# A change to a kernel

A Trainium2 kernel in Tile. Each change is traced through the code before it is run; then its result is given, and at the end why.

## The inputs

From the reference program:

~~~python
D_MODEL = 1024
BATCH = 1
SEQ = 1024
DEPTH = 1
N_HEADS = 8
QK_NOPE_DIM = 64
QK_ROPE_DIM = 32
V_HEAD_DIM = 64
Q_LORA_RANK = 384
KV_LORA_RANK = 256
ROPE_BASE = 10000.0
Q_BLOCK = 128
QK_DIM = QK_NOPE_DIM + QK_ROPE_DIM
ATTN_WIDTH = N_HEADS * V_HEAD_DIM
CONV_CHANNELS = 512
CONV_KERNEL = 31
N_GROUPS = 4
EXPERTS_PER_GROUP = 8
TOP_K_IN_GROUP = 2
D_EXPERT = 128
EPS = 1e-6
SPLIT_POINTS = tuple(int(v) for v in np.cumsum([Q_LORA_RANK, KV_LORA_RANK, QK_ROPE_DIM, 2 * CONV_CHANNELS]))
IN_COLS = Q_LORA_RANK + KV_LORA_RANK + QK_ROPE_DIM + 2 * CONV_CHANNELS + 2 * D_MODEL
kernel_name = "hybrid_mla_conformer_hmoe_adaln"
_drawn_inputs = setup_inputs
def setup_inputs(seed: int = 0) -> dict:
    key = jax.random.key(seed)
    ks = iter(jax.random.split(key, 32))
    L, D = DEPTH, D_MODEL
    def nrm(shape, scale):
        return jax.random.normal(next(ks), shape, jnp.float32) * scale
    x = nrm((BATCH, SEQ, D), 1.0)
    c = nrm((BATCH, D), 1.0)
    offsets = jax.random.randint(next(ks), (BATCH, 1), 0, 1024, dtype=jnp.int32)
    positions = offsets + jnp.arange(SEQ, dtype=jnp.int32)[None, :]
    G, E, F = N_GROUPS, EXPERTS_PER_GROUP, D_EXPERT
    return {
        "x": x, "c": c, "positions": positions,
        "ada_w": nrm((L, D, 6 * D), 0.5 * D ** -0.5),
        "ada_b": nrm((L, 6 * D), 0.02),
        "norm1_g": 1.0 + nrm((L, D), 0.02),
        "norm2_g": 1.0 + nrm((L, D), 0.02),
        "w_in": nrm((L, D, IN_COLS), D ** -0.5),
        "q_norm_g": 1.0 + nrm((L, Q_LORA_RANK), 0.02),
        "w_uq": nrm((L, Q_LORA_RANK, N_HEADS * QK_DIM), Q_LORA_RANK ** -0.5),
        "kv_norm_g": 1.0 + nrm((L, KV_LORA_RANK), 0.02),
        "w_ukv": nrm((L, KV_LORA_RANK, N_HEADS * (QK_NOPE_DIM + V_HEAD_DIM)), KV_LORA_RANK ** -0.5),
        "w_o_attn": nrm((L, ATTN_WIDTH, D), ATTN_WIDTH ** -0.5),
        "conv_w": nrm((L, CONV_KERNEL, CONV_CHANNELS), CONV_KERNEL ** -0.5),
        "conv_b": nrm((L, CONV_CHANNELS), 0.02),
        "conv_ln_g": 1.0 + nrm((L, CONV_CHANNELS), 0.02),
        "conv_ln_b": nrm((L, CONV_CHANNELS), 0.02),
        "w_conv_out": nrm((L, CONV_CHANNELS, D), CONV_CHANNELS ** -0.5),
        "w_out": nrm((L, D, D), D ** -0.5),
        "router_group_w": nrm((L, D, G), D ** -0.5),
        "router_group_b": nrm((L, G), 0.01),
        "router_expert_w": nrm((L, D, G * E), D ** -0.5),
        "router_expert_b": nrm((L, G * E), 0.01),
        "expert_w_gate": nrm((L, G, E, D, F), D ** -0.5),
        "expert_w_up": nrm((L, G, E, D, F), D ** -0.5),
        "expert_w_down": nrm((L, G, E, F, D), F ** -0.5),
        "final_norm_g": 1.0 + nrm((D,), 0.02),
    }
def setup_inputs(seed=0):
    import zlib
    import numpy as np
    out = dict(_drawn_inputs(seed))
    spreads = {}
    factors = {'ada_b': 3.121,
     'norm1_g': 8.0,
     'norm2_g': 5.187,
     'q_norm_g': 8.0,
     'w_uq': 2.967,
     'kv_norm_g': 8.0,
     'conv_b': 8.0,
     'conv_ln_g': 8.0,
     'conv_ln_b': 8.0,
     'router_group_b': 8.0,
     'router_expert_b': 8.0,
     'final_norm_g': 2.799}
    for name, (base, spread) in spreads.items():
        noise = np.random.default_rng([zlib.crc32(name.encode()), seed]).standard_normal(out[name].shape)
        drawn = base * np.exp(spread * noise) if base else spread * noise
        out[name] = __import__('jax').numpy.asarray(drawn.astype(out[name].dtype))
    for name, factor in factors.items():
        out[name] = (out[name] * factor).astype(out[name].dtype)
    return out
~~~

## The kernel

This version passes the check below. Parts that the changes do not touch are left out, as marked.

~~~python
import math
from contextlib import ExitStack
from fractions import Fraction
import numpy as np
import concourse.bass as bass
import concourse.tile as tile
from concourse import mybir
from concourse.bass import ds
from concourse.masks import make_identity
from concourse._compat import with_exitstack
F32 = mybir.dt.float32
F32R = mybir.dt.float32r
# ... lines 13 to 16 left out
OP = mybir.AluOpType
# ... lines 18 to 20 left out
P = 128
T = 1024
D = 1024
NT = T // P
KD = D // P
H = 8
DN = 64
DR = 32
DQ = DN + DR
DV = 64
QL = 384
KL = 256
# ... lines 33 to 40 left out
SCALE = DQ ** -0.5
# ... lines 42 to 44 left out
def hybrid_layer(ctx: ExitStack, tc: tile.TileContext, x, c, positions, ada_w, ada_b, norm1_g,
# ... lines 46 to 50 left out
    V, A, G, PE, SY = nc.vector, nc.scalar, nc.gpsimd, nc.tensor, nc.sync
# ... lines 52 to 57 left out
    def open_pool(name, side=None, space=None, bufs=1):
        kw = dict(name=name, bufs=bufs, reuse_waits="tile")
        if side:
            kw["side"] = side
        if space is not None:
            kw["space"] = space
        st = ExitStack()
        return st.enter_context(tc.tile_pool(**kw)), st
    consts, _s = open_pool("consts", "left")
# ... lines 67 to 70 left out
    def bank(name, tag, bufs):
        return psum.tile([P, 512], F32, name=name, tag=tag, bufs=bufs)
# ... lines 73 to 84 left out
    def f32(ap):
        return ap.bitcast(F32)
    def mm3(ps, lh, ll, rh, rl, first, last):
        PE.matmul(ps, lh, rh, start=first, stop=False)
        PE.matmul(ps, lh, rl, start=False, stop=False)
        PE.matmul(ps, ll, rh, start=False, stop=last)
# ... lines 91 to 94 left out
        V.tensor_single_scalar(di, h.bitcast(I32), 1, op=OP.arith_shift_right)
# ... lines 96 to 118 left out
    ident = consts.tile([P, P], F32, name="ident")
# ... lines 120 to 122 left out
    G.iota(iota_i, pattern=[[1, P]], base=0, channel_multiplier=0)
# ... lines 124 to 126 left out
    G.iota(pidx_i, pattern=[[0, 1]], base=0, channel_multiplier=1)
# ... lines 128 to 130 left out
    V.tensor_scalar(tri, iota_f, pidx, None, op0=OP.is_gt)
# ... lines 132 to 152 left out
    def column_vectors():
        pt = ps_tr("pcols")
        PE.transpose(pt[:, :NR], rows[:NR, :], ident[:NR, :NR])
        V.tensor_copy(cols, pt[:, :NR])
    def conv_columns():
        pt = ps_tr("pcw")
# ... lines 159 to 184 left out
        def nearest(dst, src, unit, scale=None):
# ... lines 186 to 210 left out
        V.tensor_tensor(tt, tt, r, op=OP.subtract)
# ... lines 212 to 221 left out
        A.activation(cs_t, c_sb, AF.Tanh, scale=0.5)
        V.scalar_tensor_tensor(cact, cs_t, 1.0, c_sb, op0=OP.add, op1=OP.mult)
# ... lines 224 to 229 left out
        V.tensor_single_scalar(tmp, src, 16, op=OP.arith_shift_right)
        V.tensor_copy(hi, tmp)
        V.tensor_single_scalar(tmp, src, 65535, op=OP.bitwise_and)
# ... lines 233 to 236 left out
        V.tensor_scalar(dst, tmp, 0.0, NEG, op0=OP.is_gt, op1=OP.mult)
# ... lines 238 to 243 left out
        pr = pro.tile([1, 2, NT], F32, name="pos_r")
# ... lines 245 to 259 left out
    hT = [[hpool.tile([P, KD, 512], F32R, name=f"hT{n}{s}") for s in "hl"] for n in range(2)]
# ... lines 261 to 276 left out
    def x_square(t):
        n, i = divmod(t, 4)
        A.activation(hT[n][1][:, 2 * i:2 * i + 2].rearrange("p a b -> p (a b)"), xts[t], AF.Square,
                     accum_out=ms[:, t:t + 1])
# ... lines 281 to 320 left out
    def ada_steps(j, k0, k1):
        acc = ada_accs(j)[0]
        for k in range(k0, k1):
            w, c1 = adaw_[j][k // 4][:, k % 4], cact[:, k:k + 1]
# ... lines 325 to 329 left out
    def ada_pool(j):
        acc = ada_accs(j)[1]
        for k in range(KS, KD):
            w, c1 = adaw_[j][k // 4][:, k % 4], cact[:, k:k + 1]
            to = acc if k == KS else w
            if k in AK:
                A.activation(to, w, AF.Copy, scale=c1)
            else:
                G.tensor_scalar(to, w, c1, 0.0, op0=OP.mult, op1=OP.add)
            if k > KS:
                G.tensor_tensor(acc, acc, w, op=OP.add)
    def ada_products(j):
        yield from ada_steps(j, 0, KS)
        V.tensor_tensor(ada_acc[j][0], ada_acc[j][0], ada_acc[j][1], op=OP.add)
    ada_ps = {}
    def ada_sum(j):
        ada_ps[j] = ps_o(f"pf{j}")
        for b in range(2):
            PE.matmul(ada_ps[j][:, b:b + 1], ada_acc[j][0][:, b], ones_c, start=True, stop=True)
# ... lines 349 to 359 left out
    def ada_block(b):
        acc = sb.tile([P, D], F32, name=f"acc{b}", tag="acc", bufs=1)
        for k in range(KD):
            w = sb.tile([P, D], F32, name=f"aw{b}{k}", tag="aw", bufs=4)
            SY.dma_start(w, adaw[:, k, b])
            if k == 0:
                V.tensor_scalar_mul(acc, w, cact[:, 0:1])
            else:
                V.scalar_tensor_tensor(acc, w, cact[:, k:k + 1], acc, op0=OP.mult, op1=OP.add)
        p = ps_o(f"pa{b}")
        for j in range(KD):
            PE.matmul(p[:, j:j + 1], acc[:, j * P:(j + 1) * P], ones_c, start=True, stop=True)
        V.tensor_tensor(ada[:, 8 * b:8 * b + 8], p[:, :KD],
                        cols[:, R_AB + 8 * b:R_AB + 8 * b + 8], op=OP.add)
    def lo_part(lo, full, hi):
        G.tensor_tensor(lo, full, f32(hi), op=OP.subtract)
    def h_lo(n, k):
        lo_part(hT[n][1][:, k], xn[n, k], hT[n][0][:, k])
    def w_split(w, hi, lo):
        A.copy(hi, w)
# ... lines 380 to 399 left out
    UW = T + CK - 1
    u, cacc = [], []
    for j in range(4):
        ut = cvp.tile([P, UW], F32, name=f"u{j}", tag="cu", bufs=4)
        G.memset(ut[:, :CK - 1], 0.0)
        u.append(ut)
    def glu(j, n, pa, pb):
        th = sa.tile([P, 512], F32, name=f"th{j}{n}", tag="th", bufs=2)
        A.activation(th, pb, AF.Tanh, scale=0.5)
# ... lines 409 to 413 left out
    order_s.enter_context(tc.manual_schedule(engines={mybir.EngineType.SP}))
    order_t = ExitStack()
    order_t.enter_context(tc.manual_schedule())
# ... lines 417 to 446 left out
    def second_half(k):
        p = x_trans(1, k)
        A.activation(xn[1, k], p, AF.Identity, scale=s1[:, k:k + 1], bias=ada[:, k:k + 1])
        A.copy(hT[1][0][:, k], xn[1, k])
# ... lines 451 to 454 left out
    for k in range(1, KD + 1):
# ... lines 456 to 466 left out
        if k == 4:
            streams.append(x_norm(4, 8))
# ... lines 469 to 471 left out
        A.copy(hT[0][0][:, k - 1], xn[0, k - 1])
# ... lines 473 to 497 left out
    def conv_taps(j, k0, k1):
        if k0 == 0:
            cacc.append(cvp.tile([P, UW], F32, name=f"cacc{j}", tag="ca", bufs=4))
        a = cacc[j][:, :T]
        for k in range(k0, k1):
            if k == 0:
                V.tensor_scalar(a, u[j][:, :T], cw[:, j, 0:1], cols[:, R_CB + j:R_CB + j + 1],
                                op0=OP.mult, op1=OP.add)
            else:
                V.scalar_tensor_tensor(a, u[j][:, k:k + T], cw[:, j, k:k + 1], a,
# ... lines 508 to 511 left out
    NL = QL + KL + DR
    sl, sl_s = open_pool("sl", "right")
    wl = []
    for k in range(KD):
        w = sa.tile([P, NL], F32, name=f"wl{k}", tag="raw", bufs=3)
        SY.dma_start(w, w_in2[k * P:(k + 1) * P, :NL])
        hi = sl.tile([P, NL], F32R, name=f"wlh{k}")
        lo = sl.tile([P, NL], F32R, name=f"wll{k}")
        A.copy(hi, w)
        G.tensor_tensor(lo, w, f32(hi), op=OP.subtract)
        wl.append((hi, lo))
    for t in range(NT):
        n, i = divmod(t, 4)
        z = sa.tile([P, NL], F32, name=f"z{t}", tag="th", bufs=2)
        for c0, c1 in ((0, QL), (QL, NL)):
            p = ps_mm(f"pz{t}{c0}")
            for k in range(KD):
                hh, hl = (hT[n][s][:, k, i * P:(i + 1) * P] for s in range(2))
                mm3(p[:, :c1 - c0], hh, hl, wl[k][0][:, c0:c1], wl[k][1][:, c0:c1], k == 0, k == KD - 1)
            A.copy(z[:, c0:c1], p[:, :c1 - c0])
        A.dma_start(lscr[t * P:(t + 1) * P, :], z)
    sl_s.close()
    sb, sb_s = open_pool("sb2", "right")
    s2row = consts.tile([P, 32], F32, name="s2row")
    def ada_rest():
# ... lines 537 to 541 left out
        PE.transpose(p[:32, :P], s2row, ident)
# ... lines 543 to 545 left out
    bst = consts.tile([P, NT, 6], F32, name="bst")
    mv = consts.tile([P, NT, 2], F32, name="mv")
    vv = consts.tile([P, NT], F32, name="vv")
    cs = []
    def conv_stats():
        tokn = [sb.tile([P, CC], F32, name=f"tokn{t}", tag="xn", bufs=8) for t in range(NT)]
        for t in range(NT):
            p = ps_tr(f"cT{t}")
            for j in range(4):
                PE.transpose(p[:, j * P:(j + 1) * P], cacc[j][:, t * P:(t + 1) * P], ident)
            V.bn_stats(bst[:, t], p)
            V.bn_aggr(mv[:, t], bst[:, t])
            A.copy(tokn[t], p)
        V.tensor_copy(vv, mv[:, :, 1])
        rsqrt(rstd, vv, 1.0, EPS)
        for t in range(NT):
            V.tensor_scalar(tokn[t], tokn[t], mv[:, t, 0:1], rstd[:, t:t + 1],
                            op0=OP.subtract, op1=OP.mult)
        for j in range(4):
            ch = cvp.tile([P, T], F32R, name=f"csh{j}", tag="cu", bufs=4)
            cl = cvp.tile([P, T], F32R, name=f"csl{j}", tag="ca", bufs=4)
            cs.append((ch, cl))
        return tokn
    def conv_act(n, tokn):
        for j in range(4):
            ch, cl = cs[j]
            p = ps_tr(f"cB{j}{n}")
            for i in range(4):
                PE.transpose(p[:, i * P:(i + 1) * P], tokn[4 * n + i][:, j * P:(j + 1) * P], ident)
# ... lines 575 to 578 left out
            A.activation(th, xg, AF.Tanh, scale=0.5)
            V.scalar_tensor_tensor(xg, th, 1.0, xg, op0=OP.add, op1=OP.mult)
            sl = slice(n * 512, (n + 1) * 512)
            A.activation(ch[:, sl], xg, AF.Copy, scale=0.5)
            V.scalar_tensor_tensor(cl[:, sl], xg, 0.5, f32(ch[:, sl]), op0=OP.mult, op1=OP.subtract)
    for m in range(16):
        w = w_cols(f"wg{m}", C0 + 2 * CC + m * P)
        for n in range(2):
            p = proj(w, n, f"pg{m}{n}")
            gt = sa.tile([P, 512], F32, name=f"gt{m}{n}", tag="gt", bufs=2)
            A.activation(gt, p, AF.Tanh, scale=0.5)
# ... lines 590 to 599 left out
    sc, sc_s = open_pool("sc", "right")
    lnp, lnp_s = open_pool("lnp", "right")
    sa_s.close()
    hpool_s.close()
    sp, sp_s = open_pool("sp", "left")
    ctx.enter_context(sp_s)
    slot_of = {}
    def slot(name, i, shape, dt=F32):
        pool, n_ = slot_of[i]
        return pool.tile(shape, dt, name=name, tag=n_, bufs=1)
    def add_slots(letter, pool, n_):
        for i in range(n_):
            slot_of[f"{letter}{i}"] = (pool, f"{letter}{i}")
    add_slots("S", sp, 18)
    lp, lp_s = open_pool("lp", "left")
    latT = [[lp.tile([P, 5, 512], F32R, name=f"lat{n}{s}") for s in "hl"] for n in range(2)]
    def rope(eng, dst, src, cosb, sinb, tmp):
# ... lines 617 to 620 left out
        eng.tensor_tensor(dst[:, :NF], a[:, 0], b[:, 1], op=OP.subtract)
        eng.tensor_tensor(dst[:, NF:], a[:, 1], b[:, 0], op=OP.add)
    def lat_small(tg, pool):
        return [pool.tile([P, NT, w], F32, name=f"{tg}{nm}") for nm, w in (("kpe", DR), ("lss", 2), ("lrs", 2))]
    def load_lat(tg, pool, small, alloc, bank_, latT, halves):
        kpe, lss, lrs = small
        for n in halves:
            ln = []
            for i in range(4):
                t = 4 * n + i
                w = alloc(f"{tg}ln{t}")
                SY.dma_start(w, lscr[t * P:(t + 1) * P, :])
                for s, (c0, c1) in enumerate(((0, QL), (QL, QL + KL))):
                    A.activation(latT[n][0][:, i, :c1 - c0], w[:, c0:c1], AF.Square,
                                 scale=(1.0, (QL / KL) ** 0.5)[s], accum_out=lss[:, t, s:s + 1])
                ln.append(w)
            t4 = slice(4 * n, 4 * n + 4)
            rsqrt(lrs[:, t4].rearrange("p t s -> p (t s)"), lss[:, t4].rearrange("p t s -> p (t s)"),
                  1.0 / QL, EPS)
            for i in range(4):
                t = 4 * n + i
                w = ln[i]
                rt = pool.tile([P, 2, 2, NF], F32, name=f"{tg}rt{t}", tag="rt", bufs=2)
                rope(G, kpe[:, t], w[:, QL + KL:], cosT[:, t], sinT[:, t], rt)
                A.activation(w[:, :QL], w[:, :QL], AF.Copy, scale=lrs[:, t, 0:1])
                V.tensor_scalar_mul(w[:, QL:QL + KL], w[:, QL:QL + KL], lrs[:, t, 1:2])
            for cc in range(5):
                p = bank_(f"{tg}lT{n}{cc}")
                for i in range(4):
                    PE.transpose(p[:, i * P:(i + 1) * P], ln[i][:, cc * P:(cc + 1) * P], ident)
                A.copy(latT[n][0][:, cc], p)
                V.tensor_tensor(latT[n][1][:, cc], p, f32(latT[n][0][:, cc]), op=OP.subtract)
    def conv_out(m):
# ... lines 654 to 657 left out
        A.copy(wh, w)
        G.tensor_tensor(wlo, w, f32(wh), op=OP.subtract)
# ... lines 660 to 667 left out
            SY.dma_start(mscr[m][:, sl_], g)
    lsm = lat_small("m", lp)
    kpe = lsm[0]
    for n in range(2):
        conv_out(n)
        load_lat("m", lp, lsm, lambda nm: lnp.tile([P, NL], F32, name=nm, tag="ln", bufs=4), ps_tr, latT, (n,))
    gneg = consts.tile([P, 3], F32, name="gneg")
    V.tensor_scalar_mul(gneg, cols[:, R_QG:R_QG + 3], -1.0)
    wq = []
    for k in range(3):
        w = lnp.tile([P, H // 2, 2, DQ], F32, name=f"wuq{k}", tag="raw", bufs=1)
        SY.dma_start(w.rearrange("p a b d -> p (a b d)"), w_uq[0][k * P:(k + 1) * P, :])
        hi = slot(f"wqh{k}", f"S{10 + 2 * k}", [P, H, P], F32R)
        lo = slot(f"wql{k}", f"S{11 + 2 * k}", [P, H, P], F32R)
        tmp = lnp.tile([P, H // 2, 2, P], F32, name=f"wqt{k}", tag="wt", bufs=1)
        g, gm = cols[:, R_QG + k:R_QG + k + 1], gneg[:, k:k + 1]
        HF = DR // 2
        for par in range(2):
            o_n, o_p = (0, DN) if par == 0 else (DN, 0)
            src_, dst_ = w[:, :, par], tmp[:, :, par]
            A.activation(dst_[:, :, o_n:o_n + DN], src_[:, :, :DN], AF.Copy, scale=g)
            A.activation(dst_[:, :, o_p:o_p + DR], src_[:, :, DN:], AF.Copy, scale=g)
            V.tensor_scalar_mul(dst_[:, :, o_p + DR:o_p + DR + HF], src_[:, :, DN + HF:], gm)
            V.tensor_scalar_mul(dst_[:, :, o_p + DR + HF:o_p + 2 * DR], src_[:, :, DN:DN + HF], g)
        flat = tmp.rearrange("p a b d -> p (a b) d")
        A.copy(hi, flat)
        G.tensor_tensor(lo, flat, f32(hi), op=OP.subtract)
        wq.append((hi, lo))
        conv_out(2 + k)
    wk = [slot(f"wk{s}", f"S{16 + i}", [P, 2, H, DN], F32R) for i, s in enumerate("hl")]
    wv = [slot(f"wv{s}", f"S{6 + i}", [P, 2, H, DV], F32R) for i, s in enumerate("hl")]
    for k in range(2):
        w = lnp.tile([P, H, DN + DV], F32, name=f"wukv{k}", tag="wt", bufs=1)
        SY.dma_start(w.rearrange("p h e -> p (h e)"), w_ukv[0][k * P:(k + 1) * P, :])
        g = cols[:, R_KG + k:R_KG + k + 1]
        for (hi, lo), o in ((wk, 0), (wv, DN)):
            A.activation(hi[:, k], w[:, :, o:o + DN], AF.Copy, scale=g)
            V.scalar_tensor_tensor(lo[:, k], w[:, :, o:o + DN], g, f32(hi[:, k]), op0=OP.mult, op1=OP.subtract)
    tabs = [slot(f"tab{s}", f"S{4 + i}", [P, T]) for i, s in enumerate("eo")]
    for n in range(2):
        tok3 = lnp.tile([P, 4, 3 * DN], F32, name=f"tok3{n}", tag="raw", bufs=1)
        V.memset(tok3, 1.0)
        for i, tb in enumerate((cosT, cosT, sinT, sinT)):
            V.tensor_copy(tok3[:, :, DN + i * NF:DN + (i + 1) * NF], tb[:, 4 * n:4 * n + 4])
        for par in range(2):
            p = ps_tr(f"tb{par}{n}")
            for i in range(4):
                PE.transpose(p[:, i * P:(i + 1) * P], tok3[:, i, par * DN:par * DN + P], ident)
            A.copy(tabs[par][:, n * 512:(n + 1) * 512], p)
    for m in range(5, KD):
        conv_out(m)
    lnp_s.close()
# ... lines 720 to 725 stand in the diff
    HB = 512
    zer = aw.tile([P, HB], BF16, name="zer")
    V.memset(zer, 0.0)
    def pe_rows(par):
        return slice(DN, P) if par == 0 else slice(0, DN)
    def fill_kpe(tg, kpe, tmp, tiles):
        V.tensor_copy(tmp.rearrange("p t (r d) -> p t r d", d=DR),
                      kpe[:, :, None, :].to_broadcast([P, NT, P // DR, DR]))
        for n in range(2):
            p = bank(f"{tg}kp{n}", "up", 2)
            for i in range(4):
                PE.transpose(p[:, i * P:(i + 1) * P], tmp[:, 4 * n + i], ident)
            for par, hi, lo in tiles[n]:
                r = pe_rows(par)
                A.copy(hi[r], p[r])
                V.tensor_tensor(lo[r], p[r], f32(hi[r]), op=OP.subtract)
    def proj_keys(tg, pr, n, latT, pair):
        p = bank(f"{tg}uk{pr}{n}", "up", 2)
        for k in range(2):
            w = [wk[s][:, k, 2 * pr:2 * pr + 2].rearrange("p h e -> p (h e)") for s in range(2)]
            mm3(p, w[0], w[1], latT[n][0][:, 3 + k], latT[n][1][:, 3 + k], k == 0, k == 1)
        for par in range(2):
            r = slice(par * DN, (par + 1) * DN)
            hi, lo = pair[par]
            A.copy(hi[r], p[r])
            V.tensor_tensor(lo[r], p[r], f32(hi[r]), op=OP.subtract)
    def proj_query(tg, h, n, latT, q, v):
        p = bank(f"{tg}uq{h}{n}", "up", 2)
        for k in range(3):
            mm3(p, wq[k][0][:, h], wq[k][1][:, h], latT[n][0][:, k], latT[n][1][:, k], k == 0, k == 2)
# ... lines 756 to 764 stand in the diff
            w = min(HB, L - c0)
            p = bank(f"{nm}S{c0}", "S", 3)
            kh, kl = kT[c0 // HB]
            mm3(p[:, :w], q[0][:, qs], q[1][:, qs], kh[:, :w], kl[:, :w], True, True)
            for a0, a1, mk in mask(c0, c0 + w):
                V.tensor_tensor_reduce(s[:, a0:a1], p[:, a0 - c0:a1 - c0], mk, scale=1.0, scalar=-3.0e38,
                                       op0=OP.add, op1=OP.max, accum_out=m[:, nm_:nm_ + 1])
                nm_ += 1
# ... lines 773 to 779 stand in the diff
            p = bank(f"{nm}pp{b0}", "pp", 2)
            for b in range(b0, b1):
                PE.transpose(p[:, (b - b0) * P:(b - b0 + 1) * P], s[:, b * P:(b + 1) * P], ident)
            A.copy(pT[:, b0 * P:b1 * P], p[:, :(b1 - b0) * P])
    def values(pr, i, nb, pTs, po):
        for b in range(nb):
# ... lines 786 to 817 stand in the diff
        next_query(par, 0)
    Vp = [slot(f"V{i}", f"S{i}", [P, 2, H, DV]) for i in range(4)]
    Vt = [Vp[t // 2][:, t % 2] for t in range(NT)]
    for t in range(NT):
        n, i = divmod(t, 4)
        p = bank(f"uv{t}", "S", 3)
        for k in range(2):
            lh, ll = (latT[n][s][:, 3 + k, i * P:(i + 1) * P] for s in range(2))
            mm3(p, lh, ll, wv[0][:, k].rearrange("p h e -> p (h e)"), wv[1][:, k].rearrange("p h e -> p (h e)"),
                k == 0, k == 1)
# ... lines 828 to 834 stand in the diff
    for pr in range(H // 2):
        for n in range(2):
            u0 = 16 * pr + 8 * n
            if n == 0:
                jobs = [(0, lambda pr=pr: next_query(2 * pr, 1)), (2, lambda pr=pr: proj_keys("m", pr, 1, latT, kb1)),
                        (4, lambda pr=pr: next_query(2 * pr + 1, 1))]
            elif pr + 1 < H // 2:
                jobs = [(0, lambda pr=pr + 1: next_query(2 * pr, 0)),
                        (2, lambda pr=pr + 1: proj_keys("m", pr, 0, latT, kb0[pr % 2])),
                        (4, lambda pr=pr + 1: next_query(2 * pr + 1, 0))]
            else:
                jobs = []
            for d, f in jobs:
# ... lines 848 to 864 stand in the diff
            if 0 <= v < NU:
                transposed(f"u{v}", units[v][2] + 1, *st[v])
            v = u - AV
# ... lines 868 to 882 stand in the diff
    ctx.enter_context(wp_s)
    add_slots("W", wp, 9)
    wov_ = []
    for k in range(4):
        w = slot(f"wp{k}", "W8", [P, D])
        SY.dma_start(w, w_o_attn[0][k * P:(k + 1) * P, :])
        hi = slot(f"wph{k}", f"W{2 * k}", [P, D], F32R)
        lo = slot(f"wpl{k}", f"W{2 * k + 1}", [P, D], F32R)
        A.copy(hi, w)
        G.tensor_tensor(lo, w, f32(hi), op=OP.subtract)
        wov_.append((hi, lo))
    vreg = nc.values_load(vflag[0:1, 0:1], min_val=0, max_val=1)
    with tc.If(vreg > 0):
        fb, fb_s = open_pool("fb", "right")
        def fbig(name, tag, bufs=1, dt=F32):
# ... lines 898 to 911 stand in the diff
            for n in range(2):
                proj_keys("f", pr, n, flat_, fk[n])
            for n in range(2):
# ... lines 915 to 923 stand in the diff
                    pTs = []
                    for par in range(2):
# ... lines 926 to 938 stand in the diff
    xp, xp_s = open_pool("xp", "right")
# ... lines 940 to 954 stand in the diff
        SY.dma_start(t_, bass.AP(tensor=a.tensor, offset=a.offset, ap=[[0, P], [1, D]]))
        return t_
    NR_ = 8 + E
    GP = 8
    rw = xp.tile([P, KD, NR_], F32, name="rw")
    rws = xp.tile([P, KD, NR_], F32, name="rws")
    G.memset(rw, 0.0)
    with nc.allow_non_contiguous_dma(reason="router weights have narrow rows"):
        SY.dma_start(rw[:, :, :NG], router_group_w[0].rearrange("(k p) g -> p k g", p=P))
        SY.dma_start(rw[:, :, GP:], router_expert_w[0].rearrange("(k p) g -> p k g", p=P))
    rb = xp.tile([P, NR_], F32, name="rb")
    V.memset(rb, -3.0e38)
    for ap, a0, n_ in ((router_group_b, 0, NG), (router_expert_b, GP, E)):
        SY.dma_start(rb[:, a0:a0 + n_], bass.AP(tensor=ap.tensor, offset=ap.offset, ap=[[0, P], [1, n_]]))
    V.tensor_tensor(rws, rw, s2row[:, 16:24][:, :, None].to_broadcast([P, KD, NR_]), op=OP.mult)
    shm = slot("shm", "S4", [P, KD, P])
    pcr = bank("pcr", "lg", 1)
    for k in range(KD):
        A.copy(shm[:, k], s2row[:, 8 + k:9 + k].to_broadcast([P, P]))
        PE.matmul(pcr[:, :NR_], shm[:, k], rw[:, k], start=(k == 0), stop=(k == KD - 1))
    V.tensor_tensor(rb, rb, pcr[:, :NR_], op=OP.add)
    gt1b = bc_row("gt1b", "S3", 0)
    wov = []
    def split_wout(k, s_hi, s_lo):
        raw = slot(f"wor{k}", f"S{4 + k % 2}", [P, D])
        SY.dma_start(raw, w_out[0][k * P:(k + 1) * P, :])
        (V if k % 2 else G).tensor_tensor(raw, raw, gt1b, op=OP.mult)
        hi, lo = slot(f"woh{k}", s_hi, [P, D], F32R), slot(f"wol{k}", s_lo, [P, D], F32R)
        A.copy(hi, raw)
        V.tensor_tensor(lo, raw, f32(hi), op=OP.subtract)
        wov.append((hi, lo))
    yT = {}
    for n in range(2):
        for m in range(KD):
            yt = slot(f"y{m}{n}", f"R{8 + m}" if n == 0 else f"S{10 + m}", [P, 2, 512], F32R)
            hi, lo = yT[m, n] = (yt[:, 0], yt[:, 1])
            sl_ = slice(n * 512, (n + 1) * 512)
            gm_ = slot(f"gm{m}{n}", f"S{(8 * n + m) % 3}", [P, 2, 512])
            g = gm_[:, 0]
            SY.dma_start(g, gscr[m][:, sl_])
            SY.dma_start(gm_[:, 1], mscr[m][:, sl_])
            p = bank(f"pm{m}{n}", "mm", 4)
            for k in range(4):
                mm3(p, wov_[k][0][:, m * P:(m + 1) * P], wov_[k][1][:, m * P:(m + 1) * P],
                    aT[k, n][0], aT[k, n][1], k == 0, k == 3)
            V.scalar_tensor_tensor(g, g, 1.0, p, op0=OP.add, op1=OP.mult)
            G.tensor_tensor(g, g, gm_[:, 1], op=OP.add)
            A.activation(hi, g, AF.Copy, scale=0.5)
            V.scalar_tensor_tensor(lo, g, 0.5, f32(hi), op0=OP.mult, op1=OP.subtract)
            if n == 0 and m % 2:
                k = m // 2
                split_wout(k, *((("R16", "R17"), ("R18", "R19"), ("S6", "S7"), ("S8", "S9"))[k]))
        for k in (4, 5) if n == 0 else (6, 7):
            split_wout(k, f"R{2 * k - 8}", f"R{2 * k - 7}")
# ... lines 1009 to 1017 left out
    for t in range(NT):
        for s in range(2):
            G.tensor_scalar(vals[:, t, s, 0:1], pidx, float(t * P + 1), None, op0=OP.add)
    tab = bank("tab", "tab", 1)
    def sm(name, shape, dt=F32):
        return xp.tile([P] + shape, dt, name=name, tag=name, bufs=2)
    cns, route_end = {}, [None, None]
    def route(t, p, rst):
        lg = sm("lg", [NR_])
        V.scalar_tensor_tensor(lg, p, rst, rb, op0=OP.mult, op1=OP.add)
        g8, gi, e8, ei = sm("g8", [8]), sm("gi", [8], U32), sm("e8", [8]), sm("ei", [8], U32)
        V.max(g8, lg[:, :GP])
        V.max_index(gi, g8, lg[:, :GP])
        goh = sm("goh", [NG])
        V.tensor_scalar(goh, iota_f[:, :NG], gi[:, 0:1], None, op0=OP.is_equal)
        pr = sm("pr", [NG, NE])
        V.tensor_tensor(pr, lg[:, GP:].rearrange("p (g e) -> p g e", e=NE),
                        goh[:, :, None].to_broadcast([P, NG, NE]), op=OP.mult)
        es = sm("es", [NE])
# ... lines 1037 to 1039 left out
        oh = sm("oh", [2, NE])
        for s in range(2):
            V.tensor_scalar(oh[:, s], iota_f[:, :NE], ei[:, s:s + 1], None, op0=OP.is_equal)
        V.tensor_tensor(ohs[:, t].rearrange("p s (g e) -> p s g e", e=NE),
                        goh[:, None, :, None].to_broadcast([P, 2, NG, NE]),
                        oh[:, :, None, :].to_broadcast([P, 2, NG, NE]), op=OP.mult)
        cn = sm("cn", [E], BF16)
        V.tensor_tensor(cn, ohs[:, t, 0], ohs[:, t, 1], op=OP.add)
        cns[t] = cn
        sc_ = sm("sc", [4])
        ngm, zg, p2 = (sc_[:, i:i + 1] for i in range(3))
        w1, w2 = vals[:, t, 0, 1:2], vals[:, t, 1, 1:2]
        eg4 = sm("eg4", [NG])
        V.tensor_scalar_mul(ngm, g8[:, 0:1], -1.0)
        A.activation(eg4, lg[:, :NG], AF.Exp, bias=ngm, accum_out=zg)
        route_end[0] = A.activation(p2, e8[:, 0:1], AF.Exp, scale=-1.0, bias=e8[:, 1:2]).ins
        V.scalar_tensor_tensor(w1, p2, 1.0, zg, op0=OP.add, op1=OP.mult)
        V.reciprocal(w1, w1)
        V.tensor_tensor(w2, p2, w1, op=OP.mult)
    def ranks_of(t):
        prk = bank(f"rk{t}", "lg", 1)
        PE.matmul(prk[:, :E], tri, cns[t], start=True, stop=False)
        PE.matmul(prk[:, :E], ones_b, cum, start=False, stop=True)
        V.tensor_tensor(cum, cum, cns[t], op=OP.add)
        for s in range(2):
            jk = sm(f"jk{s}", [E])
            V.scalar_tensor_tensor(jk, ohs[:, t, s], 1.0, prk[:, :E], op0=OP.mult, op1=OP.mult,
                                   accum_out=ranks[:, t, s:s + 1])
    def table_step(pt_, t, iot):
        am = sm("am", [2, P])
        V.tensor_tensor(am, iot[:, None, :].to_broadcast([P, 2, P]),
                        ranks[:, t, :, None].to_broadcast([P, 2, P]), op=OP.is_equal)
        bv = sm("bv", [2, 3, E])
        V.tensor_tensor(bv, ohs[:, t, :, None, :].to_broadcast([P, 2, 3, E]),
                        vals[:, t, :, :, None].to_broadcast([P, 2, 3, E]), op=OP.mult)
        for s in range(2):
            PE.matmul(pt_, am[:, s], bv[:, s].rearrange("p a e -> p (a e)"), start=(t == 0 and s == 0),
                      stop=(t == NT - 1 and s == 1))
    seq = ([f"W{i}" for i in (4, 5, 6, 7, 8, 3, 1, 2)] + [f"R{i}" for i in range(8, 16)]
# ... lines 1079 to 1081 left out
    for j in range(NS, 3 * E):
        seq.append(seq[min((j - NS) * (3 * E - LEAD - 1) // (3 * E - NS - 1), j - LAG)])
    raws = {}
    def load_expert(nm, places, wg_ap, wu_ap, wd_ap, after=()):
        r = [slot(f"r{q}{nm}", places[j], [P, D]) for j, q in enumerate("gud")]
        for j, a in enumerate(after):
# ... lines 1088 to 1093 left out
    def load_e(e, after=None):
# ... lines 1095 to 1105 left out
    def x1_load(t):
        x1s[t] = slot(f"x1_{t}", f"S{(t + 1) % 3}", [P, D])
        x1_in.append(SY.dma_start(x1s[t], x2[t * P:(t + 1) * P, :]).ins)
# ... lines 1109 to 1115 left out
    def trans_half(t, n):
        sl_ = slice(n * 512, (n + 1) * 512)
        if n == 0:
            x1T[t] = slot(f"x1T{t}", ("S5", "W0")[t % 2], [P, D])
        p = bank(f"x1p{t}{n}", "tr", 2)
        for i in range(4):
            k = 4 * n + i
            PE.transpose(p[:, i * P:(i + 1) * P], x1s[t][:, k * P:(k + 1) * P], ident)
        A.copy(x1T[t][:, sl_], p)
        junk = slot(f"junk{t}{n}", "S4", [P, 512])
        A.activation(junk, x1s[t][:, sl_], AF.Square, accum_out=ms2[:, t, n:n + 1])
    def scale_tile(t):
        V.tensor_tensor(ms2[:, t, 0:1], ms2[:, t, 0:1], ms2[:, t, 1:2], op=OP.add)
        c1 = slice(t, t + 1)
        rsqrt(rst2[:, c1], ms2[:, t, 0:1], 1.0 / D, EPS)
        for s in range(2):
            A.copy(vals[:, t, s, 2:3], rst2[:, c1])
    def logits_half(t, n):
        if n == 0:
            lgs[t] = bank(f"lgp{t}", *(("lg", 1) if t < NT - 1 else ("mm", 4)))
        for k in range(4 * n, 4 * n + 4):
            PE.matmul(lgs[t][:, :NR_], x1T[t][:, k * P:(k + 1) * P], rws[:, k], start=(k == 0), stop=(k == KD - 1))
    order = [(t, n, k) for t in range(NT - 2) for n in range(2) for k in range(KD)]
    KH, KM = 2, 4
    MAN = {mybir.EngineType.PE}
# ... lines 1141 to 1145 left out
    for rel, n, f in ((0, 0, lambda t: add_half(t, 0)), (2, 0, lambda t: trans_half(t, 0)),
# ... lines 1147 to 1151 left out
        for t in range(NT):
            events.setdefault(order.index((t, n, KD - 1)) + 1 + rel, []).append((f, t))
# ... lines 1154 to 1156 left out
    with tc.manual_schedule(engines=MAN):
        for i in range(max(events) + 1):
# ... lines 1159 to 1163 left out
            if i < len(order):
                t, n, k = order[i]
                if (t, n) not in pss:
                    pss[t, n] = bank(f"po{t}{n}", "mm", 4)
# ... lines 1168 to 1182 left out
    pc = bank("pcnt", "lg", 1)
    PE.matmul(pc[:, :E], ones_b, cum, start=True, stop=True)
# ... lines 1185 to 1190 left out
    V.tensor_single_scalar(nbk, nbk, 7, op=OP.arith_shift_right)
    psum_s.close()
    psum, psum_s = open_pool("psum4", space=PSUM)
    xgs = [slot(f"xg{i}", f"S{i}", [P, D]) for i in (0, 4, 1, 2)]
    NX = len(xgs)
    gathers = []
    for w in xgs[:NX - 1]:
        G.memset(w, 0.0)
    cnt = [0]
    hids = [consts.tile([P, P], F32, name=f"hid{i}", tag=t) for i, t in enumerate(("cosT", "sinT"))]
    hdr = slot("hdr", "S16", [P, 2, 2, P], F32R)
    def expert(nm, xb, raw, src, wcol, rcol, keep=None):
        i_ = cnt[0]
        cnt[0] += 1
        if i_ == NX - 1:
            with tc.issue_after(gathers[-1]):
                G.memset(xb, 0.0)
        g_ = G.indirect_dma_start(out=xb, out_offset=None, in_=xscr,
                             in_offset=bass.IndirectOffsetOnAxis(ap=src, axis=0),
                             bounds_check=T - 1, oob_is_err=False)
        gathers.append(g_.ins)
        yield
        rg, ru, rd = raw()
        rdh, rdl = (slot(f"rd{s}{nm}", f"R{2 + 2 * (i_ % 2) + j}", [P, D], F32R) for j, s in enumerate("hl"))
        if i_ < 2:
            with tc.issue_after(route_end[0]):
                A.copy(rdh, rd)
            with tc.issue_after(route_end[1]):
                V.tensor_tensor(rdl, rd, f32(rdh), op=OP.subtract)
        else:
            A.copy(rdh, rd)
            V.tensor_tensor(rdl, rd, f32(rdh), op=OP.subtract)
        A.activation(xb, xb, AF.Copy, scale=rcol)
        xT = slot(f"xT{nm}", ("S5", "W0")[i_ % 2], [P, D])
        xv = xb.rearrange("t (p k) -> t k p", k=KD)
        for q in range(2):
            p = bank(f"xp{nm}{q}", "tr", 2)
            for i in range(4):
                k = 4 * q + i
                c, ks = slice(i * P, (i + 1) * P), slice(k * P, (k + 1) * P)
                PE.transpose(p[:, c], xv[:, k, :], ident)
            for i in range(4):
# ... lines 1233 to 1237 left out
                else:
                    A.activation(xT[:, ks], p[:, c], AF.Identity, scale=h2c[:, 0, k:k + 1], bias=h2c[:, 1, k:k + 1])
        yield
        pa = bank(f"pe{nm}", "pe", 2)
        for o, w in ((0, rg), (P, ru)):
            for k in range(KD):
                ks = slice(k * P, (k + 1) * P)
                PE.matmul(pa[:, o:o + P], w[:, ks], xT[:, ks], start=(k == 0), stop=(k == KD - 1))
        hid = hids[i_ % 2]
        hdh, hdl = (hdr[:, i_ % 2, j] for j in range(2))
        A.activation(hid, pa[:, :P], AF.Tanh, scale=0.5)
        V.scalar_tensor_tensor(hid, hid, 1.0, pa[:, :P], op0=OP.add, op1=OP.mult)
        V.tensor_tensor(hid, hid, pa[:, P:2 * P], op=OP.mult)
        A.copy(hdh, hid)
        V.tensor_tensor(hdl, hid, f32(hdh), op=OP.subtract)
        yield
        ob = slot(f"ob{nm}", ("R6", "R7", "S17")[i_ % 3], [P, D])
        for n in range(2):
            sl_ = slice(n * 512, (n + 1) * 512)
            p = bank(f"pd{nm}{n}", "pd", 4)
            mm3(p, hdh, hdl, rdh[:, sl_], rdl[:, sl_], True, True)
            V.scalar_tensor_tensor(ob[:, sl_], p, wcol, gt2b[:, sl_], op0=OP.mult, op1=OP.mult)
            if keep:
                kept_last[0] = A.copy(keep[0][:, sl_], ob[:, sl_]).ins
                V.tensor_tensor(keep[1][:, sl_], ob[:, sl_], f32(keep[0][:, sl_]), op=OP.subtract)
        if keep:
            return
        G.indirect_dma_start(out=yscr, out_offset=bass.IndirectOffsetOnAxis(ap=src, axis=0),
                             in_=ob, in_offset=None, bounds_check=T - 1, oob_is_err=False,
                             compute_op=OP.add)
    last = {}
    for j, w in enumerate(seq[:3 * E]):
# ... lines 1270 to 1274 left out
    def keep_slots(e):
        kept[e] = [slot(f"{nm}{e}", next(free), [P, D], F32R) for nm in ("kh", "kl", "km")]
        at = xp.tile([P, NT], F32, name=f"at{e}", tag="at", bufs=1)
        V.tensor_scalar(at, iota_f[:, :NT], -float(P), srcf[:, e:e + 1], op0=OP.mult, op1=OP.add)
        V.tensor_tensor(kept[e][2].rearrange("p (t q) -> p t q", q=P), iota_f[:, None, :].to_broadcast([P, NT, P]),
                        at[:, :, None].to_broadcast([P, NT, P]), op=OP.is_equal)
# ... lines 1281 to 1295 left out
    gfin = slot("gfin", next(free), [P, D])
# ... lines 1297 to 1299 left out
    r0 = [slot(*a, [P, D]) for a in r0]
    r1 = [slot(f"r1{t}", next(free), [P, D]) for t in range(NT)]
# ... lines 1302 to 1308 left out
    def sum_square(t):
        c = slice(t, t + 1)
        A.activation(r1[t], r0[t], AF.Square, accum_out=ms3[:, c])
        A.activation(rt3[:, c], ms3[:, c], AF.Sqrt, scale=1.0 / D, bias=eps_c)
    def scale_steps(t):
        c = slice(t, t + 1)
        V.tensor_scalar(ms3[:, c], ms3[:, c], -0.5 / D, -0.5 * EPS, op0=OP.mult, op1=OP.add)
        V.reciprocal(rst3[:, c], rt3[:, c])
        V.scalar_tensor_tensor(rt3[:, c], rst3[:, c], ms3[:, c], rst3[:, c], op0=OP.mult, op1=OP.mult)
        V.scalar_tensor_tensor(rst3[:, c], rt3[:, c], 1.5, rst3[:, c], op0=OP.add, op1=OP.mult)
    def pre(t):
        if t in SPLIT:
            G.tensor_tensor(r1[t], r0[t], gfin, op=OP.mult)
    def finish(t):
        if t in SPLIT:
            A.activation(r1[t], r1[t], AF.Copy, scale=rst3[:, t:t + 1])
# ... lines 1325 to 1330 left out
    with tc.manual_schedule(engines={mybir.EngineType.PE}):
        for t in range(NT + 1):
            if t < NT:
                for n in range(2):
                    p = bank(f"pk{t}{n}", "pd", 4)
# ... lines 1336 to 1356 left out
        V.tensor_scalar(iot, iot, float(P), None, op0=OP.add)
# ... lines 1358 to 1371 left out
        V.tensor_scalar(top, top, 0.0, None, op0=OP.is_gt)
        V.tensor_reduce(n_x, top, axis=AX.X, op=OP.add)
# ... lines 1374 to 1401 left out
def kernel(**inputs):
# ... lines 1403 to 1409 left out
    for name in _INS:
        a = _np.ascontiguousarray(inputs[name])
        arrays[f"in_{name}_dram"] = a
        args.append(nc.dram_tensor(f"in_{name}_dram", a.shape, _mybir.dt.from_np(a.dtype), kind="ExternalInput").ap())
    for i, (shape, dtype) in enumerate(_OUTS):
        dt = _mybir.dt.from_np(_np.dtype(dtype))
        args.append(nc.dram_tensor(f"out_{i}_dram", shape, dt, kind="ExternalOutput").ap())
# ... lines 1417 to 1421 left out
~~~

## The check

Each version is built for the chip and then run in the instruction-level simulator with its race detector on. The run must end, and the outputs must be finite and agree with the reference within bounds. A version can fail by a data race, a semaphore race, a deadlock, NaN or inf, wrong values, a read of memory that it has not written, or a refusal by the build. The simulator fills memory that was never written with NaN and refuses most reads of bytes that still belong to an earlier tile. Tile gives a tile its slot at its first write; tiles of one tag take their slots in the order in which the code first writes them, while other ready work may be reordered; a deadlock over slots is found when the kernel is built.

## Change 1, to the kernel above

~~~diff
--- before.py
+++ after.py
@@ -720,6 +720,10 @@
     sc_s.close()
     cvp_s.close()
     pro_s.close()
+    rp0, rp0_s = open_pool("rp0", "right")
+    ctx.enter_context(rp0_s)
+    for i in range(4):
+        slot_of[f"R{i}"] = (rp0, f"R{i}")
     aw, aw_s = open_pool("aw", "right")
     psum_s.close()
     psum, psum_s = open_pool("psum2", space=PSUM)
@@ -756,9 +760,9 @@
         V.tensor_tensor(v, p, tabs[h % 2][:, n * 512:(n + 1) * 512], op=OP.mult)
         A.copy(q[0], v)
         G.tensor_tensor(q[1], v, f32(q[0]), op=OP.subtract)
-    def softmax(nm, i, q, kT, nb, s, mask, rsum):
+    def softmax(nm, i, q, kT, nb, s, mask):
         L = nb * P
-        m = consts.tile([P, 4], F32, name=f"{nm}m", tag="mx", bufs=4)
+        m = consts.tile([P, 5], F32, name=f"{nm}m", tag="mx", bufs=5)
         qs = slice(i % 4 * P, (i % 4 + 1) * P)
         nm_ = 0
         for c0 in range(0, L, HB):
@@ -773,7 +777,10 @@
         if nm_ == 3:
             V.tensor_tensor(m[:, 1:2], m[:, 1:2], m[:, 2:3], op=OP.max)
         V.tensor_scalar(m[:, 3:4], m[:, 0:1], m[:, min(nm_, 2) - 1:min(nm_, 2)], -SCALE, op0=OP.max, op1=OP.mult)
-        A.activation(s[:, :L], s[:, :L], AF.Exp, scale=SCALE, bias=m[:, 3:4], accum_out=rsum)
+        rs = m[:, 4:5]
+        A.activation(s[:, :L], s[:, :L], AF.Exp, scale=SCALE, bias=m[:, 3:4], accum_out=rs)
+        V.reciprocal(rs, rs)
+        G.tensor_scalar(s[:, :L], s[:, :L], rs, 0.0, op0=OP.mult, op1=OP.add)
     def transposed(nm, nb, s, pT):
         for b0 in range(0, nb, 4):
             b1 = min(nb, b0 + 4)
@@ -786,32 +793,35 @@
             for par in range(2):
                 PE.matmul(po[par * DV:(par + 1) * DV, i % 4 * P:(i % 4 + 1) * P], Vt[b][:, 2 * pr + par],
                           pTs[par][:, b * P:(b + 1) * P], start=(b == 0), stop=(b == nb - 1))
-    def head_sums(tg, pr, n):
-        return consts.tile([P, 4, 2], F32, name=f"{tg}rs{pr}{n}", tag="rs", bufs=2)
-    def take(pr, n, po, rs, rb):
+    def take(pr, n, po):
         A.copy(attT[pr][:, n * 512:(n + 1) * 512], po)
-        V.reciprocal(rs, rs)
-        G.tensor_copy(rb.rearrange("p i (h d) -> p i h d", d=DV), rs[:, :, :, None].to_broadcast([P, 4, 2, DV]))
-    def divide(tg, pr, n, rb):
-        p = bank(f"{tg}rT{pr}{n}", "up", 2)
-        for i in range(4):
-            PE.transpose(p[:, i * P:(i + 1) * P], rb[:, i], ident)
-        a = attT[pr][:, n * 512:(n + 1) * 512]
-        V.tensor_tensor(a, a, p, op=OP.mult)
+    def split_att(cc, n):
+        at = aT[cc, n]
+        src_ = attT[cc][:, n * 512:(n + 1) * 512]
+        A.copy(at[0], src_)
+        V.tensor_tensor(at[1], src_, f32(at[0]), op=OP.subtract)
     def causal(i):
         def mask(c0, c1):
             d0 = i * P
             r = [(c0, min(c1, d0), zer[:, :min(c1, d0) - c0])] if d0 > c0 else []
             return r + ([(d0, c1, mdiag[:, i])] if c1 > d0 else [])
         return mask
-    kb0 = [[[aw.tile([P, 512], F32R, name=f"kb{b}{par}{s}") for s in "hl"] for par in range(2)] for b in range(2)]
+    kb0 = [[], []]
+    for par in range(2):
+        w = slot(f"kb0{par}", f"R{par}", [P, 2, 512], F32R)
+        kb0[0].append([w[:, s] for s in range(2)])
+        kb0[1].append([aw.tile([P, 512], F32R, name=f"kb1{par}{s}") for s in "hl"])
     kb1 = [[aw.tile([P, 512], F32R, name=f"kc{par}{s}") for s in "hl"] for par in range(2)]
     kp4 = slot("kp4", "S8", [P, NT, P])
     fill_kpe("m", kpe, kp4, [[(par, *kb0[b][par]) for b in range(2) for par in range(2)],
                              [(par, *kb1[par]) for par in range(2)]])
     qb = {}
     def next_query(h, n):
-        qb[h, n] = [aw.tile([P, 512], F32R, name=f"q{s}{h}{n}", tag=f"q{s}{n}", bufs=2) for s in "hl"]
+        if n:
+            qb[h, n] = [aw.tile([P, 512], F32R, name=f"q{s}{h}", tag=f"q{s}", bufs=2) for s in "hl"]
+        else:
+            w = slot(f"q0{h}", f"R{2 + h % 2}", [P, 2, 512], F32R)
+            qb[h, n] = [w[:, s] for s in range(2)]
         proj_query("m", h, n, latT, qb[h, n], aw.tile([P, 512], F32, name=f"qv{h}{n}", tag="qv", bufs=2))
     proj_keys("m", 0, 0, latT, kb0[0])
     for par in range(2):
@@ -828,7 +838,7 @@
         A.copy(Vt[t].rearrange("p h e -> p (h e)"), p)
     attT = [slot(f"att{i}", f"S{6 + i}", [P, T]) for i in range(4)]
     ORDER = ((3, 0, 2, 1), (7, 4, 6, 5))
-    AT, AV, AD = 3, 5, 8
+    AT, AV = 4, 6
     units = [(pr, n, i, par) for pr in range(H // 2) for n in range(2) for i in ORDER[n] for par in range(2)]
     NU = len(units)
     side = {}
@@ -848,17 +858,20 @@
                 side.setdefault(u0 + d, []).append(f)
     st = {}
     acc = {}
+    aT = {}
+    def early_split():
+        for cc in range(4):
+            at = slot(f"at{cc}0", f"R{cc}", [P, 2, 512], F32R)
+            aT[cc, 0] = (at[:, 0], at[:, 1])
+            split_att(cc, 0)
     with tc.manual_schedule(engines={mybir.EngineType.PE}):
-        for u in range(NU + AD + 1):
+        for u in range(NU + AV):
             if u < NU:
                 pr, n, i, par = units[u]
-                if u % 8 == 0:
-                    acc[pr, n] = [None, head_sums("m", pr, n)]
-                st[u] = (aw.tile([P, T], F32, name=f"s{u}", tag="sm", bufs=4),
+                st[u] = (aw.tile([P, T], F32, name=f"s{u}", tag="sm", bufs=5),
                          aw.tile([P, T], F32, name=f"pT{u}", tag="pt", bufs=4))
                 kT = [kb0[pr % 2][par], kb1[par]]
-                softmax(f"u{u}", i, qb[2 * pr + par, n], kT, i + 1, st[u][0], causal(i),
-                        acc[pr, n][1][:, i % 4, par:par + 1])
+                softmax(f"u{u}", i, qb[2 * pr + par, n], kT, i + 1, st[u][0], causal(i))
                 for f in side.get(u, ()):
                     f()
             v = u - AT
@@ -868,15 +881,12 @@
             if 0 <= v < NU and v % 2:
                 pr, n, i, _ = units[v]
                 if v % 8 == 1:
-                    acc[pr, n][0] = bank(f"mo{pr}{n}", "o", 1)
-                values(pr, i, i + 1, [st[v - 1][1], st[v][1]], acc[pr, n][0])
+                    acc[pr, n] = bank(f"mo{pr}{n}", "o", 1)
+                values(pr, i, i + 1, [st[v - 1][1], st[v][1]], acc[pr, n])
                 if v % 8 == 7:
-                    acc[pr, n].append(aw.tile([P, 4, P], F32, name=f"rb{pr}{n}", tag="rb", bufs=1))
-                    take(pr, n, *acc[pr, n])
-            v = u - AD
-            if 0 <= v < NU and v % 8 == 7:
-                pr, n = units[v][:2]
-                divide("m", pr, n, acc[pr, n][2])
+                    take(pr, n, acc[pr, n])
+                    if (pr, n) == (H // 2 - 1, 0):
+                        early_split()
     aw_s.close()
     lp_s.close()
     wp, wp_s = open_pool("wp", "left")
@@ -898,14 +908,15 @@
             return fb.tile([P, T], dt, name="f" + name, tag=tag, bufs=bufs)
         flat_ = [[fb.tile([P, 5, 512], F32R, name=f"flat{n}{s}") for s in "hl"] for n in range(2)]
         fsm = lat_small("f", fb)
-        load_lat("f", fb, fsm, lambda nm: fb.tile([P, NL], F32, name=nm, tag="k", bufs=4),
+        load_lat("f", fb, fsm, lambda nm: fb.tile([P, NL], F32, name=nm, tag=("s", "pt", "pt", "mk")[int(nm[3:]) % 4],
+                                                  bufs=(1, 2, 2, 1)[int(nm[3:]) % 4]),
                  lambda nm: bank(nm, "up", 2), flat_, range(2))
         pbh, pbl = fbig("bh", "bh"), fbig("bl", "bl")
         pbi, pbt = fbig("bi", "s", 1, I32), fbig("bt", "pt", 2, I32)
         SY.dma_start(pbi, pos_row)
         int_halves(pbh, pbl, pbi, pbt)
-        fk = [[fb.tile([P, 2, 512], F32R, name=f"fk{n}{par}", tag="k", bufs=4) for par in range(2)] for n in range(2)]
-        fk = [[[w[:, s] for s in range(2)] for w in fk[n]] for n in range(2)]
+        fk = [[aT[par, 0] for par in range(2)],
+              [[fb.tile([P, 512], F32R, name=f"fk{par}{s}") for s in "hl"] for par in range(2)]]
         fill_kpe("f", fsm[0], fbig("kp4", "s").rearrange("p (t c) -> p t c", c=P),
                  [[(par, *fk[n][par]) for par in range(2)] for n in range(2)])
         for pr in range(H // 2):
@@ -915,9 +926,9 @@
                 fq = []
                 for par in range(2):
                     h = 2 * pr + par
-                    fq.append([fb.tile([P, 512], F32R, name=f"fq{s}{h}{n}", tag="q" + s, bufs=2) for s in "hl"])
-                    proj_query("f", h, n, flat_, fq[par], fb.tile([P, 512], F32, name=f"fv{h}{n}", tag="rb", bufs=1))
-                po, rs = bank(f"fo{pr}{n}", "o", 1), head_sums("f", pr, n)
+                    fq.append(aT[2 + par, 0])
+                    proj_query("f", h, n, flat_, fq[par], fb.tile([P, 512], F32, name=f"fv{h}{n}", tag="qv", bufs=1))
+                po = bank(f"fo{pr}{n}", "o", 1)
                 for i in range(4 * n, 4 * n + 4):
                     mk = fbig(f"mk{pr}{i}", "mk")
                     later_than(mk, pbh, pbl, i, mk)
@@ -926,13 +937,13 @@
                         nm = f"f{pr}{i}{par}"
                         s = fbig("s" + nm, "s")
                         softmax(nm, i, fq[par], [fk[c][par] for c in range(2)], NT, s,
-                                lambda c0, c1: [(c0, c1, mk[:, c0:c1])], rs[:, i % 4, par:par + 1])
+                                lambda c0, c1: [(c0, c1, mk[:, c0:c1])])
                         pTs.append(fbig("pT" + nm, "pt", 2))
                         transposed(nm, NT, s, pTs[par])
                     values(pr, i, NT, pTs, po)
-                rb = fb.tile([P, 4, P], F32, name=f"frb{pr}{n}", tag="rb", bufs=1)
-                take(pr, n, po, rs, rb)
-                divide("f", pr, n, rb)
+                take(pr, n, po)
+        for cc in range(4):
+            split_att(cc, 0)
         fb_s.close()
     psum_s.close()
     psum, psum_s = open_pool("psum3", space=PSUM)
@@ -940,15 +951,12 @@
     ctx.enter_context(xp_s)
     rp, rp_s = open_pool("rp", "right")
     ctx.enter_context(rp_s)
-    add_slots("R", rp, 20)
-    aT = {}
-    for n in range(2):
-        for cc in range(4):
-            at = slot(f"at{cc}{n}", f"R{4 * n + cc}", [P, 2, 512], F32R)
-            aT[cc, n] = (at[:, 0], at[:, 1])
-            src_ = attT[cc][:, n * 512:(n + 1) * 512]
-            A.copy(at[:, 0], src_)
-            V.tensor_tensor(at[:, 1], src_, f32(at[:, 0]), op=OP.subtract)
+    for i in range(4, 20):
+        slot_of[f"R{i}"] = (rp, f"R{i}")
+    for cc in range(4):
+        at = slot(f"at{cc}1", f"R{4 + cc}", [P, 2, 512], F32R)
+        aT[cc, 1] = (at[:, 0], at[:, 1])
+        split_att(cc, 1)
     def bc_row(name, sl_, r):
         t_ = slot(name, sl_, [P, D])
         a = adascr[8 * r:8 * r + 8, :]
~~~

### Trace

1. The diff, hunk by hunk.
 - Hunk 1: pool `rp0` opens on the right before `aw`; tags R0..R3 move into it.
 - Hunk 2: `softmax` loses `rsum`; `m` becomes [P,5] with 5 buffers.
 - Hunk 3: the row sum goes to `m[:, 4:5]`, VectorE inverts it, and GpSimd scales `s` in place.
 - Hunk 4: `head_sums` and `divide` go and `take` shrinks. `split_att` is new. `kb0[0]` moves to R0/R1, and the n=0 queries move to R2/R3.
 - Hunks 5 and 6: AT=4, AV=6, AD goes; `early_split` writes `at{cc}0` into R0..R3; tag `sm` gets 5 buffers; `acc` holds only the bank.
 - Hunks 7 to 9: the `If` block takes row tiles from tags s/pt/mk, keys from `aT[0..1,0]` and fresh tiles, and queries from `aT[2..3,0]`, then re-splits.
 - Hunk 10: R4..R19 are registered in `rp`; only n=1 is split there.

2. Does the pool order nest? The right side, after `sc`, `cvp` and `pro` close, holds `rp0`, `aw`. `aw` closes, `fb` opens and closes, then `xp` and `rp` open. `ctx` unwinds `rp`, `xp`, `wp`, `rp0`, `sp`: right side rp, xp, rp0 and left side wp, sp. Both are last-in first-out.

3. Is there space?
 - Attention phase, left: `sp` 18×4 = 72 KiB, `lp` 40 KiB of latents plus about 1 KiB.
 - Attention phase, right: R 16, `zer` 1, `kb0[1]` 8, `kb1` 8, q 8, qv 4, sm 20, pt 16 = 81 KiB. The sum is about 194 KiB plus consts.
 - `If` phase before the change: `sp` 72, `wp` 36, and `fb` with flat 40, small 1, k 16, bh/bl 8, s 4, pt 8, mk 4, q 8, rb 2 = 91. That is about 199 KiB plus consts, and it fitted.
 - `If` phase now: R 16 and `fb` 40+1+8+4+8+4+8+2 = 75, again 91.
 - In consts, `mx` goes from 4 tiles of 16 bytes to 5 of 20, each padded to 32 (+32 bytes), and two `rs` tiles of 32 bytes go (−64).
 The attention phase thus lies below a phase whose size did not grow and which fitted. The later phase still has 20 R slots in total.

4. Is the new softmax tail legal and ordered? `A.activation(..., accum_out=rs)` writes column 4. Columns 0..2 hold the maxima: for i=7 the mask gives (0,512), (512,896), (896,1024), so `nm_` ends at 3. Column 3 holds the bias, so nothing overlaps. `V.reciprocal(rs, rs)` reads and writes SBUF. `G.tensor_scalar(s, s, rs, 0.0, mult, add)` has SBUF operands only, in the form that `ada_pool` issues, and `s` is not PSUM. The exp, reciprocal and scaling touch the same tiles, so Tile puts semaphores between the three engines. In-place elementwise work keeps each Q7 core in its own 16 partitions, so the Trainium skill's GPSIMD page warning about another core's partitions does not arise.

5. Is the arithmetic the same? The row sum covers exactly `:L`, and `transposed` reads only `nb*P = L` columns. Scaling each query row of `s` by 1/sum before the transpose equals dividing the output column afterwards. `take` then copies a finished result. No other caller of `divide` or `head_sums` remains in the printed lines, and both `softmax` calls pass seven arguments.

6. Slots of `sm`, 5 buffers, AT=4. u=0..4 fill five. At u=5, `s5` needs `s0`, which was transposed in iteration 4, ahead in the manual PE order. At u=40 it needs `s35`, transposed at 39. At u=63 it needs `s58`, transposed at 62. No wait points forward.

7. Slots of `pt`, 4 buffers, AV=6. `pT4` is first written at u=8; `pT0` is read by values for v=1 at u=7. `pT5` at u=9 needs `pT1`, also read at 7. `pT63` at u=67 needs `pT59`, read at 65. The loop ends at u=69, where v=63 runs `values` and the last `take`. The range NU+AV reaches it exactly.

8. The output bank "o" has one buffer. The group for units 0..7 ends at u=13 with `take`; the next bank is opened at v=9, u=15. Does a start matmul wipe an open group in that bank? The two `par` halves write 64-partition ranges, which are different quadrants, and each b loop finishes before the next column block starts. By the Trainium skill's PSUM page only the bits of the written quadrants clear, and data stays, so finished blocks survive.

9. Do the moved keys and queries keep lifetimes?
 - `kb0[0]` is read by pr=0 (u≤15), rewritten for pr=2 at u=24+2=26, and read to u=47.
 - `kb0[1]` serves pr=1 and 3; it is written at u=10 and 42.
 - `q0{h}`: h=0 is read to u=6; h=2 lands in R2 at u=8. h=1 to u=7, h=3 at u=12. h=6 goes to R2 at u=40, h=7 to R3 at u=44, read through u=54 and u=55.
 - n=1 queries keep two buffers per tag: heads 0 and 1 at u=0 and 4, heads 2 and 3 at 16 and 20 after reads ending at 15.
 `w[:, s]` gives [P,512], and row slices `hi[r]` on such views are what the old `fk` used. `fill_kpe` is given all of `kb0` and `kb1` before `proj_keys` fills the other rows, so all 128 partitions are written.

10. Could `early_split` meet a live tile? It runs at v=55, u=61, straight after `take(3,0)`. The first halves of `attT[0..2]` were taken at pr=0..2. R0/R1 hold `kb0[0]`, last read at u=47; units 56..63 use `kb0[3 % 2]` = `kb0[1]`, in `aw`. R2/R3 hold heads 6 and 7 for n=0, last read at u=55, while n=1 uses tag `qh`/`ql`. Every reader that the slot waits for precedes it in code, so no cycle forms.

11. The `If` block, tags first. "fln0" gives `nm[3:]`="0". t=0,4 use `s` (1), t=1,2,5,6 use `pt` (2), t=3,7 use `mk` (1). Four tiles are live in one half, on four distinct slots; t=4 waits for the n=0 transposes, all emitted before it. Row tiles are 2688 bytes in 4096-byte slots. `pbi`, then `kp4`, then scores share `s` in sequence; each is read out before the next.

12. The `If` block, borrowed R tiles. `fk[0][par]` = `aT[par,0]` gets position rows from `fill_kpe` and the other half from `proj_keys`; `fq` = `aT[2+par,0]` is fully written by `proj_query`. Could the early split then be lost? Yes, when the branch is taken, but `for cc in range(4): split_att(cc, 0)` rewrites all four from `attT` after the last `take`. When it is skipped, the early split stands, and `attT` is unchanged. These tiles stay live through `mm3(... aT[k, n][0] ...)`, so no slot is handed out between.

13. Afterwards, `at{cc}1` goes to R4..R7 from the second halves, written after the branch. `split_wout` for k=4,5 takes R0..R3 at the end of n=0, whose matmuls are the last readers of `at{cc}0`; k=6,7 takes R4..R7 after n=1. `yT` uses R8..R15. All these tags are registered.

14. Weighing. Space, slot order, coverage of the rows and both branch outcomes close. The riskiest new access is the reuse of R0..R3 by `early_split` while units 56..63 still run; it closes on `kT = [kb0[pr % 2][par], kb1[par]]` with pr=3, and on the n=1 queries living in `aw`. The lines of `later_than` and `mdiag` are left out, but the change passes them nothing new. The forecast is that this version passes.

Verdict before the run: it passes the check (chance of passing: 88 in 100).

### Result

The version passed the check.

## Why change 1 passed

A near version deadlocked:

~~~text
DeadlockException: Deadlock detected!
Tile fbh_6289 (needed by I-6295, InstTensorCopy from kernel.py::231) is waiting for a slot of tag 'R0' of pool 'rp0' (bufs=1); all of that tag's slots are held by at00_5866.
Tile fkp4_6302 (needed by I-6303, InstTensorCopy from kernel.py::736) is waiting for a slot of tag 's' of pool 'fb' (bufs=1); all of that tag's slots are held by fbi_6291.
If the tiles on a line above must be live at the same time, raise bufs= for their tag or give some of them another tag.
  line 1425, in kernel: with _tile.TileContext(nc, schedule_with_timeline_sim=True) as tc:
~~~

From that version to this one:

~~~diff
--- before.py
+++ after.py
@@ -909,12 +909,13 @@
         flat_ = [[fb.tile([P, 5, 512], F32R, name=f"flat{n}{s}") for s in "hl"] for n in range(2)]
         fsm = lat_small("f", fb)
-        load_lat("f", fb, fsm, lambda nm: fb.tile([P, NL], F32, name=nm, tag="k", bufs=4),
+        load_lat("f", fb, fsm, lambda nm: fb.tile([P, NL], F32, name=nm, tag=("s", "pt", "pt", "mk")[int(nm[3:]) % 4],
+                                                  bufs=(1, 2, 2, 1)[int(nm[3:]) % 4]),
                  lambda nm: bank(nm, "up", 2), flat_, range(2))
-        pbh, pbl = (slot(f"fb{s}", f"R{i}", [P, T]) for i, s in enumerate("hl"))
+        pbh, pbl = fbig("bh", "bh"), fbig("bl", "bl")
         pbi, pbt = fbig("bi", "s", 1, I32), fbig("bt", "pt", 2, I32)
         SY.dma_start(pbi, pos_row)
         int_halves(pbh, pbl, pbi, pbt)
-        fk = [[fb.tile([P, 2, 512], F32R, name=f"fk{n}{par}", tag="k", bufs=4) for par in range(2)] for n in range(2)]
-        fk = [[[w[:, s] for s in range(2)] for w in fk[n]] for n in range(2)]
+        fk = [[aT[par, 0] for par in range(2)],
+              [[fb.tile([P, 512], F32R, name=f"fk{par}{s}") for s in "hl"] for par in range(2)]]
         fill_kpe("f", fsm[0], fbig("kp4", "s").rearrange("p (t c) -> p t c", c=P),
                  [[(par, *fk[n][par]) for par in range(2)] for n in range(2)])
@@ -926,6 +927,5 @@
                 for par in range(2):
                     h = 2 * pr + par
-                    w = slot(f"fq{h}{n}", f"R{2 + par}", [P, 2, 512], F32R)
-                    fq.append([w[:, s] for s in range(2)])
+                    fq.append(aT[2 + par, 0])
                     proj_query("f", h, n, flat_, fq[par], fb.tile([P, 512], F32, name=f"fv{h}{n}", tag="qv", bufs=1))
                 po = bank(f"fo{pr}{n}", "o", 1)
~~~

The easiest place to break was the `If` block's use of R0..R3. Each tag there has one buffer (`bufs=1` in `slot`), and `early_split` has already put `at{cc}0` in it. Those tiles are read after the block, by `mm3` with `aT[k, n][0]`, so their slots cannot be released inside it.

The passing version asks R0..R3 for no new slot inside the block. It writes into the tiles that hold them: `fk = [[aT[par, 0] for par in range(2)],` and `fq.append(aT[2 + par, 0])`. Afterwards `split_att(cc, 0)` restores all four from `attT`. `pbh, pbl` come from `fb`.

The near version instead took `slot(f"fb{s}", f"R{i}", [P, T])`. Its message names that wait: `fbh_6289` needs R0, held by `at00_5866`. The second line, `fkp4_6302` waiting on `fbi_6291`, likely follows: `int_halves` reads `pbi` and cannot finish without `fbh`. Its `slot(f"fq{h}{n}", f"R{2 + par}", ...)` asks for R2/R3 in the same way; the message does not name it.

The deciding rule, with the code's `bufs=1`: a second tile of a tag waits at least until the holder's last access, read or write, is done. Behaviour on a chip was not run.

The trace in hindsight. Step 12 decided it: "These tiles stay live through `mm3(... aT[k, n][0] ...)`, so no slot is handed out between". Step 14 ranked `early_split` as riskiest, though the near run shows that the borrowed tiles in the block were at least as exposed; step 12 had closed that.

Step 1 misnumbers the hunks: the diff has eleven. The change to `acc` in the loop is in hunks 6 and 7, the `If` block is hunks 8 to 10, and the registration of R4..R19 is hunk 11. Its account of their content holds, and nothing later rests on the numbers. Step 13 is incomplete. Its "yT uses R8..R15" covers n=0 only; for n=1 the code uses S10..S17.

The space sums in step 3 recount to 81, 194, 91 and 199 KiB; the total with consts was never formed, and the successful build settles the fit. Step 14 rested on left-out `later_than` and `mdiag`; the pass settles them for the simulator only, and only on the paths that the run took.

To carry over. When a change prepares tiles in single-buffer tags before a conditional block and needs scratch inside it, check whether the block asks those tags for new tiles or rewrites the live ones, and whether each rewritten tile is restored before its later reader.
